# A change to a kernel

A Trainium2 kernel in raw Bass. Each change is traced through the code before it is run; then its result is given, and at the end why.

## The inputs

From the reference program:

~~~python
D_MODEL = 1024
BATCH = 1
SEQ = 1024
DEPTH = 1
DEC_BATCH = 8
DEC_SEQ = 8
PAST_LEN = 1024
PAGE_SIZE = 128
D_RNN = D_MODEL
N_RNN_BLOCKS = 8
RNN_BLOCK = D_RNN // N_RNN_BLOCKS
CONV_W = 4
RG_C = 8.0
N_HEADS = 8
HEAD_DIM = 64
KV_DIM = 2 * HEAD_DIM
D_ATTN = N_HEADS * KV_DIM
D_FF = 3 * D_MODEL
FFN_CONV_W = 3
N_BUCKETS = 32
MAX_DISTANCE = 128
Q_BLOCK = 128
EPS = 1e-6
D_IN = D_RNN + 3 * D_ATTN + 2 * D_MODEL
kernel_name = 'hawk_diffattn_gated_merge_convffn_step'
~~~

The reference program's inputs, by name, type and shape:

~~~text
x_prompt: float32 [1, 1024, 1024]
x_sample: float32 [8, 8, 1024]
cache_k: float32 [1, 80, 128, 8, 128]
cache_v: float32 [1, 80, 128, 8, 128]
page_table: int32 [8, 8]
state_rglru_h: float32 [1, 8, 1024]
state_rglru_conv: float32 [1, 8, 3, 1024]
state_ffn_conv: float32 [1, 8, 2, 6144]
w_in: float32 [1, 1024, 6144]
conv_w: float32 [1, 4, 1024]
conv_b: float32 [1, 1024]
rg_w_a: float32 [1, 8, 128, 128]
rg_b_a: float32 [1, 1024]
rg_w_x: float32 [1, 8, 128, 128]
rg_b_x: float32 [1, 1024]
rg_a_param: float32 [1, 1024]
lambda_q1: float32 [1, 64]
lambda_k1: float32 [1, 64]
lambda_q2: float32 [1, 64]
lambda_k2: float32 [1, 64]
subln_g: float32 [1, 128]
rel_bias: float32 [32, 8]
w_out: float32 [1, 1024, 1024]
norm_attn: float32 [1, 1024]
norm_ffn: float32 [1, 1024]
w_up: float32 [1, 1024, 6144]
ffn_conv_w: float32 [1, 3, 6144]
ffn_conv_b: float32 [1, 6144]
w_down: float32 [1, 3072, 1024]
norm_final: float32 [1024]
~~~

## The kernel

This version passes the check below. Parts that the changes do not touch are left out, as marked.

~~~python
import math
from contextlib import ExitStack, contextmanager
import numpy as np
import concourse.bass as bass
from concourse import mybir
F32 = mybir.dt.float32
F32R = mybir.dt.float32r
I32 = mybir.dt.int32
ALU = mybir.AluOpType
ACT = mybir.ActivationFunctionType
D = 1024
SEQ = 1024
# ... lines 13 to 20 left out
DFF = 3 * D
# ... lines 22 to 63 left out
def norm_tiles(nc, sb, sem, name, load, gain, dst_hi, dst_lo, ident, ps, NT=9):
# ... lines 65 to 154 left out
def setup(nc, sb, sem, ins, c):
# ... lines 156 to 195 left out
    with nc.Block() as block:
# ... lines 197 to 263 left out
        def _(dve):
# ... lines 265 to 277 left out
            dve.tensor_scalar(ltmp[:, 1:2], ltmp[:, 0:1], -LAMBDA_INIT, None, ALU.add).then_inc(s_nl, 1)
# ... lines 279 to 294 left out
            dve.tensor_scalar(sp_t[:, 2, :], sp_t[:, 1, :], 1.0, None, ALU.add).then_inc(s_w, 1)
            dve.wait_ge(s_ln, 1)
            link(dve.tensor_scalar(sp_t[:, 4, :], sp_t[:, 2, :], -1.0, None, ALU.add))
# ... lines 298 to 301 left out
            link(dve.tensor_tensor(sp_t[:, 4, :], sp_t[:, 4, :], sp_t[:, 0, :], ALU.add))
            link(dve.tensor_tensor(sp_t[:, 4, :], sp_t[:, 4, :], sp_t[:, 1, :], ALU.mult))
            link(dve.tensor_scalar(sp_t[:, 5, :], sp_t[:, 5, :], 0.0, None, ALU.max))
            link(dve.tensor_tensor(sp_t[:, 4, :], sp_t[:, 4, :], sp_t[:, 5, :], ALU.add))
# ... lines 306 to 337 left out
    return next(cc for cc, (off, n) in enumerate(CHUNKS) if off <= t < off + n)
def heads(nc, sb, sem, ins, outs, c):
    ps = c.ps
    ring = [ps[:, 0, :], ps[:, 1, :]]
    S = [ps[:, 2:4, :].rearrange("p a n -> p (a n)"), ps[:, 4:6, :].rearrange("p a n -> p (a n)")]
# ... lines 343 to 361 left out
    E = [sb("E0", [128, SEQ], F32), sb("E1", [128, SEQ], F32)]
# ... lines 363 to 434 left out
    str_done = sem("str_done")
# ... lines 436 to 465 left out
    with nc.Block() as block:
        @block.sync
        def _(sp):
# ... lines 469 to 479 left out
            def body(f, last):
# ... lines 481 to 486 left out
                for s in TURN:
# ... lines 488 to 508 left out
                    if s[0] == "ST":
                        sp.wait_ge(str_done, now(f, 1, 0))
# ... lines 511 to 536 left out
        def _(act):
# ... lines 538 to 549 left out
            def body(f, last):
# ... lines 551 to 556 left out
                for s in TURN:
# ... lines 558 to 655 left out
                    elif s[0] == "ST":
                        act.wait_ge(t_done, cur(f, NTB, TBANK[s]))
                        act.wait_ge(st_out, 64 * f + 64)
                        act.activation(st_rows[:, :], tb[0:NST, 0:128], ACT.Copy).then_inc(str_done, 1)
                        act.wait_ge(str_done, now(f, 1, 0))
# ... lines 661 to 692 left out
        def _(dve):
# ... lines 694 to 711 left out
            def body(f, last):
# ... lines 713 to 718 left out
                for s in TURN:
# ... lines 720 to 759 left out
                    elif s[0] == "P" and s[1] == XR:
# ... lines 761 to 765 left out
                        link(dve.tensor_scalar(xc[:, cc % 2, 0:np_], prompt[0], par("conv_w", 0), par("conv_b"),
                                               ALU.mult, ALU.add))
                        for k in range(1, CONV_W):
                            ins_ = dve.scalar_tensor_tensor(out=xc[:, cc % 2, 0:np_], in0=prompt[k], scalar=par("conv_w", k),
                                                            in1=xc[:, cc % 2, 0:np_], op0=ALU.mult, op1=ALU.add)
                            if k < CONV_W - 1 or cc == 2:
                                link(ins_)
                        if cc == 2:
                            samp = xc[:, cc % 2, np_:n].rearrange("p (b t) -> p b t", b=DEC_B)
                            link(dve.tensor_scalar(samp, xs[:, :, 0:DEC_T], par("conv_w", 0), par("conv_b"),
                                                   ALU.mult, ALU.add))
                            for k in range(1, CONV_W):
                                ins_ = dve.scalar_tensor_tensor(out=samp, in0=xs[:, :, k:k + DEC_T],
                                                                scalar=par("conv_w", k), in1=samp,
                                                                op0=ALU.mult, op1=ALU.add)
# ... lines 781 to 783 left out
                    elif s[0] == "P" and s[1] == GA:
# ... lines 785 to 787 left out
                        link(dve.scalar_tensor_tensor(out=ga[:, off:off + n], in0=mt[:, off:off + n], scalar=1.0,
                                                      in1=ga[:, off:off + n], op0=ALU.add, op1=ALU.mult))
# ... lines 790 to 801 left out
                    elif s[0] == "GE":
                        dve.wait_ge(ta_done, now(f, 1, 0))
                        dve.scalar_tensor_tensor(out=mg[:, :], in0=mg[:, :], scalar=1.0, in1=mt[:, :],
                                                 op0=ALU.add, op1=ALU.mult).then_inc(m2_done, 1)
                    elif s[0] == "GM":
# ... lines 807 to 814 left out
                        link(dve.tensor_tensor(b_s, b_s, tmp8[:, :], ALU.add))
                        link(dve.memset(a_s, 0.0))
                    elif s[0] == "GC":
                        link(dve.tensor_tensor_scan(ga[:, :], aa[:, :], gb[:, :], 0.0, ALU.mult, ALU.add))
# ... lines 819 to 835 left out
                    elif s[0] == "SM":
# ... lines 837 to 848 left out
                        for i in range(2):
                            dve.tensor_tensor_reduce(out=E[i][:, 0:n], in0=S[i][:, 0:n], in1=bias[:, c0:c0 + n],
                                                     scale=1.0, scalar=-3e38, op0=ALU.add, op1=ALU.max,
# ... lines 852 to 858 left out
                        dve.scalar_tensor_tensor(out=E[0][:, 0:n], in0=E[0][:, 0:n], scalar=rden[:, 0:1],
                                                 in1=E[1][:, 0:n], op0=ALU.mult, op1=ALU.add).then_inc(w_done, 1)
# ... lines 861 to 875 left out
                    elif s[0] == "FG":
                        dve.wait_ge(gb_done, now(f, 3, 2))
                        dve.wait_ge(on_done, cur(f, 4, 3))
                        link(dve.scalar_tensor_tensor(out=mg[:, 0:SEQ], in0=gb[:, 0:SEQ], scalar=1.0,
                                                      in1=mg[:, 0:SEQ], op0=ALU.add, op1=ALU.mult))
                        link(dve.scalar_tensor_tensor(out=mg[:, 0:SEQ], in0=ga[:, 0:SEQ], scalar=0.5,
                                                      in1=mg[:, 0:SEQ], op0=ALU.mult, op1=ALU.add))
                        link(dve.tensor_scalar(c.gb_new[:, bass.ds(f, 1), :].rearrange("p a n -> p (a n)"),
                                               gb[:, SEQ:NTOK], 0.5, 0.5, ALU.mult, ALU.add))
# ... lines 885 to 888 left out
        def _(pe):
# ... lines 890 to 892 left out
            def body(f, last):
                for s in TURN:
                    if s[0] == "P":
# ... lines 896 to 901 left out
                        for k in range(KT):
                            for i, (w, x) in enumerate(((w_hi, c.h_hi), (w_hi, c.h_lo), (w_lo, c.h_hi))):
                                last_ = pe.matmul(ring[e % 2][:, 0:n], w[:, g % 3, k, :], x[:, k, off:off + n],
                                                  start=(k == 0 and i == 0), stop=(k == KT - 1 and i == 2))
                        last_.then_inc(ring_done, 1)
                    elif s[0] == "G":
# ... lines 908 to 912 left out
                        for gi, part in enumerate(("r", "i")):
                            e = RING[s + (part,)]
                            ring_free_wait(pe, f, e)
                            for i, (w, x) in enumerate(((rg_hi, xc_hi), (rg_hi, xc_lo), (rg_lo, xc_hi))):
                                last_ = pe.matmul(ring[e % 2][:, 0:n], w[:, gi, :], x[:, cc % 2, 0:n],
                                                  start=(i == 0), stop=(i == 2))
                            last_.then_inc(ring_done, 1)
                    elif s[0] == "TR":
# ... lines 921 to 927 left out
                        for b, n, _ in blocks_of(cc):
                            last_ = pe.transpose(tb[0:n, b:b + 128], kvf[:, slot, b:b + n], c.ident[:, :])
                        last_.then_inc(t_done, 1)
# ... lines 931 to 935 left out
                    elif s[0] == "QK":
# ... lines 937 to 941 left out
                        for i in range(2):
                            part = slice(64 * i, 64 * i + 64)
                            for k0 in range(0, nk, 512):
                                n = min(512, nk - k0)
                                for x, (a, b) in enumerate(((q_hi, k_hi), (q_hi, k_lo), (q_lo, k_hi))):
                                    last_ = pe.matmul(S[i][:, k0:k0 + n], a[part, 128 * j:128 * (j + 1)],
                                                      b[part, k0:k0 + n], start=(x == 0), stop=(x == 2))
                        last_.then_inc(qk_done, 1)
                    elif s[0] == "TW":
# ... lines 951 to 954 left out
                        for b in range(nb):
                            kb = 4 * part + b
                            last_ = pe.transpose(tb[:, 128 * b:128 * (b + 1)], E[0][:, 128 * kb:128 * (kb + 1)],
                                                 c.ident[:, :])
                        last_.then_inc(t_done, 1)
                    elif s[0] == "PV":
# ... lines 961 to 964 left out
                        for kb in range(nkb):
                            if kb == 4:
                                pe.wait_ge(t_free, cur(f, NTB, TBANK[("TW", 2 * p + 1, 1)]))
                            for i, (v, w) in enumerate(((v_hi, wt_hi), (v_lo, wt_hi), (v_hi, wt_lo))):
                                last_ = pe.matmul(ob[:, 0:256], v[:, kb, :], w[:, kb, :],
                                                  start=(kb == 0 and i == 0), stop=(kb == nkb - 1 and i == 2))
                        last_.then_inc(pv_done, 1)
# ... lines 972 to 982 left out
def sampled(nc, sb, sem, ins, outs, c):
# ... lines 984 to 1062 left out
    with nc.Block() as block:
# ... lines 1064 to 1225 left out
        def _(dve):
# ... lines 1227 to 1235 left out
            link(dve.tensor_scalar(sgn[:, 0:1], c.neglam[:, :], -1.0, None, ALU.add))
            link(dve.tensor_tensor(sgn[:, 1:2], sgn[:, 0:1], sel[:, NS:NS + 1], ALU.mult))
            link(dve.tensor_scalar(sgn[:, 1:2], sgn[:, 1:2], 1.0, None, ALU.add))
# ... lines 1239 to 1249 left out
            def body(b, u):
# ... lines 1251 to 1274 left out
                if has(b, 0):
# ... lines 1276 to 1279 left out
                    dve.tensor_tensor_reduce(out=P[:, :].rearrange("p (a n) -> p a n", a=3), in0=S3,
                                             in1=sbias[:, :].rearrange("p (a n) -> p a n", a=3), scale=1.0,
                                             scalar=-3e38, op0=ALU.add, op1=ALU.max,
# ... lines 1283 to 1302 left out
            dve.tensor_tensor(mf, mf, of, ALU.add).then_inc(mgn_done, 1)
def out_projection(nc, sb, sem, ins, c):
# ... lines 1305 to 1340 left out
    with nc.Block() as block:
# ... lines 1342 to 1398 left out
        def _(dve):
# ... lines 1400 to 1413 left out
            def body(t, u):
# ... lines 1415 to 1426 left out
                if not (isinstance(t, int) and t > 8):
# ... lines 1428 to 1431 left out
                    dve.tensor_tensor(x2, x2, ps[0:n, 2 * u:2 * u + 2, :].rearrange("p a n -> p (a n)"),
                                      ALU.add).then_inc(x2_done, 1)
# ... lines 1434 to 1453 left out
                            for i, (m, w) in enumerate(((m_hi, w_hi), (m_hi, w_lo), (m_lo, w_hi))):
                                last = pe.matmul(ps[0:n, 2 * u + hf, :], m[:, u, k, 0:n], w[:, k, cols],
                                                 start=(k == 0 and i == 0), stop=(k == KT - 1 and i == 2))
                    last.then_inc(mm_done, 1)
                if not (isinstance(t, int) and t == 0):
                    s, v = t - 1, 1 - u
                    n = NS if isinstance(t, int) and t == 9 else 128
                    pe.wait_ge(xn_done, s + 1)
                    pe.wait_ge(h2lo_done, 2 * s + 2)
                    for q in range(2):
                        for k in range(4):
                            last = pe.transpose(ps[:, 4 + 2 * v + q, 128 * k:128 * k + n],
                                                xn[0:n, v, 512 * q + 128 * k:512 * q + 128 * (k + 1)],
                                                c.ident[0:n, 0:n])
                        last.then_inc(t_done, 1)
            all_turns(pe, body)
GF = 3
NG = DFF // 128 // GF
NT = 9
NUP = 6 * GF
def mixer(nc, sb, sem, ins, outs, c):
    ps = c.ps
    raw = sb("f_raw", [128, 3, KT, 128], F32)
    w_hi = sb("f_w_hi", [128, 2, KT, 128], F32R)
    w_lo = sb("f_w_lo", [128, 2, KT, 128], F32R)
    d_hi = sb("d_hi", [128, GF, D], F32R)
    d_lo = sb("d_lo", [128, GF, D], F32R)
    a_hi = sb("a_hi", [128, GF, NTOK], F32R)
    a_lo = sb("a_lo", [128, GF, NTOK], F32R)
    gl = sb("gl", [128, NTOK], F32)
    yc = sb("yc", [128, 3, 384], F32)
    carry = sb("f_carry", [128, 2, 2], F32)
    fst = sb("y_st", [128, NT, 3], F32)
    eps = sb("y_eps", [128, 1], F32)
    yn = [raw[:, u, :, :].rearrange("p k n -> p (k n)") for u in range(3)]
    gain = gl[:, 0:D]
    junk = yc[:, :, :].rearrange("p a n -> p (a n)")[:, 0:D]
    g_in = sem("y_g_in")
    eps_set = sem("y_eps_set")
    ssq_done = sem("y_ssq_done")
    std_done = sem("y_std_done")
    inv_done = sem("y_inv_done")
    yn_done = sem("y_yn_done")
    y_out = [sem(f"y_out{u}") for u in range(3)]
    yp, ys = flat(outs["y_prompt"]), flat(outs["y_sample"])
    fprm = sb("fprm", [128, 2, DFF // 128, FROW], F32)
    NST = (FCONV_W - 1) * (1 + DEC_B)
    stc = sb("f_stc", [128, 2 * GF, NST], F32)
    st_rows = sb("f_st_rows", [NST, 2, 128 * GF], F32)
    prm = sb("f_prm", [128, 2, FROW], F32)
    raw_in = [sem(f"f_raw_in{u}") for u in range(3)]
    prm_in = sem("f_prm_in")
    prm_done = sem("f_prm_done")
    whi_done = sem("f_whi_done")
    wlo_done = sem("f_wlo_done")
    dhi_done = sem("dhi_done")
    dlo_done = sem("dlo_done")
    up_done = sem("up_done")
    y_done = sem("f_y_done")
    cv_done = sem("cv_done")
    gl_done = sem("gl_done")
    av_done = sem("av_done")
    ahi_done = sem("ahi_done")
    alo_done = sem("alo_done")
    stc_done = sem("f_stc_done")
    st_t = sem("f_st_t")
    pe_settled = sem("f_pe_settled")
    sp_settled = sem("f_sp_settled")
    str_done = sem("f_str_done")
    st_out = sem("f_st_out")
    dn_done = sem("dn_done")
    add_done = sem("add_done")
    chain = sem("f_chain")
    LINKS = c.mixer_links
    w_up = ins["w_up"].rearrange("o (k p) n -> p (o k) n", p=128)
    w_dn = ins["w_down"].rearrange("o (k p) n -> p (o k) n", p=128)
    turn = []
    for j in range(GF):
        for p in range(2):
            for cc in range(3):
# ... lines 1534 to 1541 stand in the diff
                    turn.append(("DW", GF - 1))
    raws = [s for s in turn if s[0] in ("W", "DW")]
    NRAW = len(raws)
    def all_turns(eng, body):
        body(0)
        with eng.Fori(1, NG - 1) as f:
            body(f)
        body(NG - 1)
    def first(f):
        return isinstance(f, int) and f == 0
    def last_(f):
        return isinstance(f, int) and f == NG - 1
    def wait_before(eng, semaphore, f, per, i, back):
        if not (first(f) and i - back < 0):
            eng.wait_ge(semaphore, per * f + i - back + 1)
    with nc.Block() as block:
        @block.sync
        def _(sp):
            sp.dma_start(fprm[:, :, :, :], c.fprm_dram.rearrange("p (a k r) -> p a k r", a=2, r=FROW))\
              .then_inc(prm_in, 16)
            def load(f, r):
                kind, i = raws[r % NRAW]
                f = f + r // NRAW
                if kind == "W":
                    f = f + i // (2 * GF)
                    i = i % (2 * GF)
                    col = 128 * GF * f + (128 * (i // 2) + DFF * (i % 2))
                    sp.dma_start(raw[:, (r + 1) % 3, :, :], w_up[:, :, bass.ds(col, 128)])\
                      .then_inc(raw_in[(r + 1) % 3], 16)
                else:
                    sp.dma_start(raw[:, (r + 1) % 3, :, :].rearrange("p k n -> p (k n)"),
                                 w_dn[:, bass.ds(GF * f + i, 1), :].rearrange("p a n -> p (a n)"))\
                      .then_inc(raw_in[(r + 1) % 3], 16)
            sp.dma_start(raw[:, 0, :, :], w_up[:, :, 0:128]).then_inc(raw_in[0], 16)
            load(0, 0)
            load(0, 1)
            def store_states(f):
                sp.wait_ge(str_done, f + 1)
                sp.sem_inc(sp_settled, 1)
                for p in range(2):
                    col = 128 * GF * f + DFF * p
                    sp.dma_start(flat(outs["ffn_conv_prompt"])[:, bass.ds(col, 128 * GF)],
                                 st_rows[0:2, p, :]).then_inc(st_out, 16)
                    sp.dma_start(flat(outs["ffn_conv_sample"])[:, bass.ds(col, 128 * GF)],
                                 st_rows[2:NST, p, :]).then_inc(st_out, 16)
            def body(f):
                r = 0
                for s in turn:
                    if s[0] in ("W", "DW"):
                        if not (last_(f) and (r + 2 >= NRAW or raws[r + 2] == ("W", 2 * GF))):
                            kind, i = raws[r - 1] if r > 0 else ("W", 0) if first(f) else ("DW", -1)
                            if kind == "W":
                                sp.wait_ge(wlo_done, 2 * GF * f + i + 1)
                            else:
# ... lines 1596 to 1602 stand in the diff
            sp.dma_start(gain, broadcast_row(ins["norm_final"], 128)).then_inc(g_in, 16)
            for t in range(NT):
                sp.wait_ge(yn_done, t + 1)
                if t < NT - 1:
                    sp.dma_start(yp[128 * t:128 * (t + 1), :], yn[t % 3]).then_inc(y_out[t % 3], 16)
                else:
                    sp.dma_start(ys[:, :], yn[t % 3][0:NS]).then_inc(y_out[t % 3], 16)
            store_states(NG - 1)
            for u in range(3):
                sp.wait_ge(y_out[u], 48)
            sp.wait_ge(st_out, 64 * NG)
        def raw_wait(eng, f, r):
# ... lines 1615 to 1624 stand in the diff
                        pe.wait_ge(add_done, 2 * NT * f + e + 1)
                        if e == 0 and not first(f):
                            pe.wait_ge(str_done, f)
                        for j in range(GF):
                            for i, (a, w) in enumerate(((a_hi, d_hi), (a_hi, d_lo), (a_lo, d_hi))):
                                l_ = pe.matmul(ps[0:n, 6 + e % 2, :], a[:, j, 128 * t:128 * t + n],
# ... lines 1631 to 1636 stand in the diff
                for i in range(2 * GF):
                    l_ = pe.transpose(ps[0:NST, 6 + i % 2, 128 * (i // 2):128 * (i // 2 + 1)], stc[:, i, :],
                                      c.ident[:, :])
                l_.then_inc(st_t, 1)
            def body(f):
                e = 0
                for s in turn:
                    if s[0] == "U":
                        j, p, cc = s[1:]
                        off, n = CHUNKS[cc]
                        if cc == 0:
                            pe.wait_ge(wlo_done, 2 * GF * f + 2 * j + p + 1)
                        wait_before(pe, cv_done, f, NUP, e, 6)
                        for k in range(KT):
                            for i, (w, x) in enumerate(((w_hi, c.h2_hi), (w_hi, c.h2_lo), (w_lo, c.h2_hi))):
                                l_ = pe.matmul(ps[:, e % 6, 0:n], w[:, p, k, :], x[:, k, off:off + n],
                                               start=(k == 0 and i == 0), stop=(k == KT - 1 and i == 2))
# ... lines 1654 to 1662 stand in the diff
            def split_up(f, i, r):
                raw_wait(act, f, r)
                if not (first(f) and i < 2):
                    act.wait_ge(up_done, NUP * f + 3 * (i - 1))
                act.activation(w_hi[:, i % 2, :, :], raw[:, (r + 1) % 3, :, :], ACT.Copy).then_inc(whi_done, 1)
            split_up(0, 0, -1)
            def state_rows(f):
                act.wait_ge(st_t, f + 1)
                if not first(f):
                    act.wait_ge(st_out, 64 * f)
                act.activation(st_rows[:, :, :], ps[0:NST, 6:8, 0:128 * GF], ACT.Copy).then_inc(str_done, 1)
            def finish(f, e):
                j, p, cc = e // 6, e // 3 % 2, e % 3
                off, n = CHUNKS[cc]
                if p == 0:
                    act.wait_ge(cv_done, NUP * f + e + 1)
                    wait_before(act, av_done, f, 3 * GF, 3 * j + cc, 3)
                    act.activation(gl[:, off:off + n], yc[:, e % 3, 0:n], ACT.Gelu_apprx_tanh)\
# ... lines 1681 to 1688 stand in the diff
                e = r = 0
                for s in turn:
                    if s[0] == "W":
# ... lines 1692 to 1698 stand in the diff
                        raw_wait(act, f, r)
                        if j == 0 and not first(f):
                            act.wait_ge(dn_done, 2 * NT * f)
                        act.activation(d_hi[:, j, :], raw[:, (r + 1) % 3, :, :].rearrange("p k n -> p (k n)"),
                                       ACT.Copy).then_inc(dhi_done, 1)
                        r += 1
                    elif s[0] == "U":
                        j, p, cc = s[1:]
                        off, n = CHUNKS[cc]
                        act.wait_ge(up_done, NUP * f + e + 1)
                        act.wait_ge(prm_done, 2 * GF * f + 2 * j + p + 1)
                        if p == 1:
                            act.wait_ge(gl_done, 3 * GF * f + 3 * j + cc + 1)
                        else:
                            wait_before(act, av_done, f, 3 * GF, 3 * j + cc, 3)
                            wait_before(act, ahi_done, f, 3 * GF, 3 * j + cc, 3)
                            wait_before(act, alo_done, f, 3 * GF, 3 * j + cc, 3)
                        act.activation(yc[:, e % 3, 0:n], ps[:, e % 6, 0:n], ACT.Identity,
                                       bias=prm[:, p, FCONV_W:FCONV_W + 1],
                                       scale=prm[:, p, FCONV_W - 1:FCONV_W]).then_inc(y_done, 1)
                        if e > 0:
                            finish(f, e - 1)
                        elif not first(f):
                            finish(f - 1, NUP - 1)
                        e += 1
            all_turns(act, body)
            finish(NG - 1, NUP - 1)
            act.wait_ge(eps_set, 1)
            act.wait_ge(alo_done, 3 * GF * NG)
            for t in range(NT):
                n = NS if t == NT - 1 else 128
                act.wait_ge(add_done, 2 * NT * (NG - 1) + 2 * t + 4)
                act.activation(junk[0:n], c.x2[0:n, t, :], ACT.Square, accum_out=fst[0:n, t, 0:1])\
                   .then_inc(ssq_done, 1)
                act.wait_ge(ssq_done, t + 1)
                act.activation(fst[0:n, t, 1:2], fst[0:n, t, 0:1], ACT.Sqrt, bias=eps[0:n, :], scale=1.0 / D)\
                   .then_inc(std_done, 1)
            state_rows(NG - 1)
        @block.vector
        def _(dve):
            dve.sem_inc(add_done, 2)
            dve.memset(eps[:, :], EPS).then_inc(eps_set, 1)
            dve.wait_ge(prm_in, 16)
            def norm(t):
                n = NS if t == NT - 1 else 128
                dve.wait_ge(std_done, t + 1)
                dve.reciprocal(fst[0:n, t, 2:3], fst[0:n, t, 1:2]).then_inc(inv_done, 1)
                dve.wait_ge(inv_done, t + 1)
                if t >= 3:
# ... lines 1748 to 1755 stand in the diff
                        x2 = c.x2[0:n, t, 512 * hf:512 * (hf + 1)]
                        dve.wait_ge(dn_done, 2 * NT * f + e + 1)
                        dve.tensor_tensor(x2, x2, ps[0:n, 6 + e % 2, :], ALU.add).then_inc(add_done, 1)
                    if last_(f) and t == 0:
# ... lines 1760 to 1766 stand in the diff
                dve.tensor_tensor(w_lo[:, i % 2, :, :], raw[:, (r + 1) % 3, :, :], w_hi[:, i % 2, :, :].bitcast(F32),
                                  ALU.subtract).then_inc(wlo_done, 1)
            split_up(0, 0, -1)
            def low_part(f, e):
                j, p, cc = e // 6, e // 3 % 2, e % 3
                off, n = CHUNKS[cc]
                if p == 1:
                    dve.wait_ge(ahi_done, 3 * GF * f + 3 * j + cc + 1)
                    dve.tensor_tensor(a_lo[:, j, off:off + n], yc[:, e % 3, 0:n],
                                      a_hi[:, j, off:off + n].bitcast(F32), ALU.subtract).then_inc(alo_done, 1)
            def body(f):
                n_ = [0]
                def link(ins_):
                    n_[0] += 1
                    ins_.then_inc(chain, 1)
                    dve.wait_ge(chain, LINKS * f + n_[0])
                e = m = r = 0
                for s in turn:
                    if s[0] == "W":
                        if not (s[1] == 2 * GF and last_(f)):
                            split_up(f, s[1], r)
                        r += 1
                    elif s[0] == "DW":
                        j = s[1]
                        dve.wait_ge(dhi_done, GF * f + j + 1)
                        dve.tensor_tensor(d_lo[:, j, :], raw[:, (r + 1) % 3, :, :].rearrange("p k n -> p (k n)"),
# ... lines 1793 to 1799 stand in the diff
                        np_ = PROMPT_OF[cc]
                        x = ps[:, e % 6, :]
                        y = yc[:, e % 3, :]
                        w = [prm[:, p, k:k + 1] for k in range(FCONV_W)]
                        if cc == 0:
                            if not (first(f) and 2 * j + p < 2):
                                dve.wait_ge(y_done, NUP * f + 3 * (2 * j + p - 1))
                            dve.tensor_copy(prm[:, p, :], fprm[:, p, bass.ds(GF * f + j, 1), :]
                                            .rearrange("p a n -> p (a n)")).then_inc(prm_done, 1)
                            dve.wait_ge(prm_done, 2 * GF * f + 2 * j + p + 1)
                        dve.wait_ge(y_done, NUP * f + e + 1)
                        link(dve.scalar_tensor_tensor(out=y[:, 1:np_], in0=x[:, 0:np_ - 1], scalar=w[1],
                                                      in1=y[:, 1:np_], op0=ALU.mult, op1=ALU.add))
                        link(dve.scalar_tensor_tensor(out=y[:, 2:np_], in0=x[:, 0:np_ - 2], scalar=w[0],
                                                      in1=y[:, 2:np_], op0=ALU.mult, op1=ALU.add))
                        if cc > 0:
                            old = carry[:, (cc - 1) % 2, :]
                            link(dve.scalar_tensor_tensor(out=y[:, 0:2], in0=old, scalar=w[0], in1=y[:, 0:2],
                                                          op0=ALU.mult, op1=ALU.add))
                            link(dve.scalar_tensor_tensor(out=y[:, 0:1], in0=old[:, 1:2], scalar=w[1],
                                                          in1=y[:, 0:1], op0=ALU.mult, op1=ALU.add))
                        if cc < 2:
                            link(dve.tensor_copy(carry[:, cc % 2, :], x[:, np_ - 2:np_]))
                        else:
                            xs = x[:, np_:n].rearrange("p (b t) -> p b t", b=DEC_B)
                            ys = y[:, np_:n].rearrange("p (b t) -> p b t", b=DEC_B)
                            state = prm[:, p, FCONV_W + 1:FROW].rearrange("p (b t) -> p b t", b=DEC_B)
                            for out_, in_, k in ((ys[:, :, 1:], xs[:, :, 0:DEC_T - 1], 1),
                                                 (ys[:, :, 2:], xs[:, :, 0:DEC_T - 2], 0),
                                                 (ys[:, :, 0:2], state, 0), (ys[:, :, 0:1], state[:, :, 1:2], 1)):
                                link(dve.scalar_tensor_tensor(out=out_, in0=in_, scalar=w[k], in1=out_,
                                                              op0=ALU.mult, op1=ALU.add))
                            if m == 0 and not first(f):
                                dve.wait_ge(st_t, f)
                            link(dve.tensor_copy(stc[:, m, 0:2], x[:, np_ - 2:np_]))
                            dve.tensor_copy(stc[:, m, 2:NST].rearrange("p (b t) -> p b t", b=DEC_B),
                                            xs[:, :, DEC_T - 2:DEC_T]).then_inc(stc_done, 1)
                            dve.wait_ge(stc_done, 2 * GF * f + m + 1)
                            m += 1
                        dve.sem_inc(cv_done, 1)
                        if p == 1:
                            dve.wait_ge(gl_done, 3 * GF * f + 3 * j + cc + 1)
                            dve.tensor_tensor(y[:, 0:n], y[:, 0:n], gl[:, off:off + n], ALU.mult).then_inc(av_done, 1)
                        if e > 0:
                            low_part(f, e - 1)
                        elif not first(f):
                            low_part(f - 1, NUP - 1)
                        e += 1
# ... lines 1848 to 1854 stand in the diff
          "norm_ffn", "w_up", "ffn_conv_w", "ffn_conv_b", "w_down", "norm_final"]
OUTPUTS = [("y_prompt", (1, SEQ, D)), ("y_sample", (DEC_B, DEC_T, D)),
           ("k_rows_prompt", (1, 1, SEQ, H, KV)), ("v_rows_prompt", (1, 1, SEQ, H, KV)),
           ("k_rows_sample", (1, DEC_B, DEC_T, H, KV)), ("v_rows_sample", (1, DEC_B, DEC_T, H, KV)),
           ("rglru_h_prompt", (1, 1, D)), ("rglru_h_sample", (1, DEC_B, D)),
           ("rglru_conv_prompt", (1, 1, CONV_W - 1, D)), ("rglru_conv_sample", (1, DEC_B, CONV_W - 1, D)),
           ("ffn_conv_prompt", (1, 1, FCONV_W - 1, 2 * DFF)),
           ("ffn_conv_sample", (1, DEC_B, FCONV_W - 1, 2 * DFF))]
class Shared:
    pass
def build(nc, ins, outs):
    c = Shared()
    c.bias_rows_dram = nc.dram_tensor("bias_rows_dram", (H, NU), F32, kind="Internal").ap()
    c.bias_tiles_dram = nc.dram_tensor("bias_tiles_dram", (H, 128, BW), F32, kind="Internal").ap()
    c.fprm_dram = nc.dram_tensor("fprm_dram", (128, 2 * DFF // 128 * FROW), F32, kind="Internal").ap()
    c.sbias_dram = nc.dram_tensor("sbias_dram", (1, 128, NKEYS), F32, kind="Internal").ap()
    c.merged_dram = nc.dram_tensor("merged_dram", (H, 128, NTOK), F32, kind="Internal").ap()
    with ExitStack() as whole:
        def scope(stack):
            return lambda name, shape, dt: stack.enter_context(nc.sbuf_tensor(name, shape, dt))
        @contextmanager
        def semaphores():
            with ExitStack() as stack:
                mine = []
                def sem(name):
                    mine.append(stack.enter_context(nc.semaphore(name)))
                    return mine[-1]
                yield sem
                with nc.Block() as block:
                    @block.gpsimd
                    def _(pool):
                        for s in mine:
                            pool.sem_clear(s)
        sb = scope(whole)
        c.ps = whole.enter_context(nc.psum_tensor("ps", [128, 8, 512], F32))
        c.tiles_out = whole.enter_context(nc.semaphore("tiles_out"))
        c.ident = sb("ident", [128, 128], F32)
        c.ones = sb("ones", [128, 128], F32)
        c.prm = sb("prm", [128, KT, NROW + 1], F32)
        c.gsub = sb("gsub", [128, 1], F32)
        c.gsub_half = sb("gsub_half", [128, 1], F32)
        c.neglam = sb("neglam", [128, 1], F32)
        c.mixer_links = MIXER_LINKS
        c.links = (DVE_LINKS_HEADS, ACT_LINKS_HEADS)
        with ExitStack() as part, semaphores() as sem:
            setup(nc, scope(part), sem, ins, c)
        upto_merge = ExitStack()
        c.q_new = scope(upto_merge)("q_new", [128, H, NS], F32)
        c.k_new = scope(upto_merge)("k_new", [128, H, NS], F32)
        c.gb_new = scope(upto_merge)("gb_new", [128, H, NS], F32)
        with ExitStack() as part:
            c.h_hi = scope(part)("h_hi", [128, KT, NTOK], F32R)
            c.h_lo = scope(part)("h_lo", [128, KT, NTOK], F32R)
            xp = flat(ins["x_prompt"])
            xsm = flat(ins["x_sample"])
            def load(eng, t, dst):
                if isinstance(t, int):
                    return eng.dma_start(dst, xsm[:, :])
                return eng.dma_start(dst, xp[bass.ds(128 * t, 128), :])
            with ExitStack() as inner, semaphores() as sem:
                norm_tiles(nc, scope(inner), sem, "n1", load, ins["norm_attn"], c.h_hi, c.h_lo, c.ident, c.ps)
            with ExitStack() as inner, semaphores() as sem:
                heads(nc, scope(inner), sem, ins, outs, c)
        with ExitStack() as part, semaphores() as sem:
            sampled(nc, scope(part), sem, ins, outs, c)
        upto_merge.close()
        with ExitStack() as part:
            c.x2 = scope(part)("x2", [128, NT, D], F32)
            c.h2_hi = scope(part)("h2_hi", [128, KT, NTOK], F32R)
            c.h2_lo = scope(part)("h2_lo", [128, KT, NTOK], F32R)
            with ExitStack() as inner, semaphores() as sem:
                out_projection(nc, scope(inner), sem, ins, c)
            with ExitStack() as inner, semaphores() as sem:
                mixer(nc, scope(inner), sem, ins, outs, c)
MIXER_LINKS = 102
DVE_LINKS_HEADS = 56
ACT_LINKS_HEADS = 8
def kernel(**inputs):
    import concourse.bacc as bacc
    from concourse.bass_utils import run_bass_kernel_spmd
# ... lines 1935 to 1947 left out
~~~

## The check

Each version is built for the chip and then run in the instruction-level simulator with its race detector on. The run must end, and the outputs must be finite and agree with the reference within bounds. A version can fail by a data race, a semaphore race, a deadlock, NaN or inf, wrong values, a read of memory that it has not written, or a refusal by the build. The simulator fills memory that was never written with NaN and refuses most reads of bytes that still belong to an earlier tile. The race detector takes semaphore waits and drains, with what follows from them, as order. Queue order serves between TensorE's matmuls and transposes, except in the row-tile case below; on another engine it does not order a compute instruction's write after an earlier compute instruction's read, whatever the distance. It also counts as data races, when nothing orders them, two engines on one PSUM bank and 32-partition quadrant, reads included; two matmuls from different row tiles of one tiling mode into one bank and quadrant; and two Pool instructions in which different Q7 cores both read or both write the same 16 partitions, the cores being counted from each operand's start partition. A wait on an engine's compute instruction covers its earlier compute instructions. Most reads of SBUF or PSUM bytes last written under another tensor's name are refused, padding included.

## Change 1, to the kernel above

~~~diff
--- before.py
+++ after.py
@@ -1534,8 +1534,8 @@
                 if cc == 0:
                     turn.append(("W", 2 * j + p + 1))
                 turn.append(("U", j, p, cc))
-                if j == 0 and p == 0 and cc == 1:
-                    turn.append(("DN",))
+                if (p, cc) in ((0, 1), (0, 2), (1, 0)) and j == 0:
+                    turn.append(("DN", 3 * p + cc - 1))
                 if j > 0 and p == 0 and cc == 1:
                     turn.append(("DW", j - 1))
                 if j == GF - 1 and p == 1 and cc == 1:
@@ -1596,7 +1596,7 @@
                                 sp.wait_ge(dlo_done, GF * f + i + 1)
                             load(f, r + 2)
                         r += 1
-                    if s[0] == "DN" and not first(f):
+                    if s == ("DN", 2) and not first(f):
                         store_states(f - 1)
             all_turns(sp, body)
             sp.wait_ge(av_done, 3 * GF * NG)
@@ -1615,10 +1615,10 @@
             eng.wait_ge(raw_in[(r + 1) % 3], 16 * (NRAW // 3) * f + 16 * ((r + 1) // 3) + 16)
         @block.tensor
         def _(pe):
-            def down(f):
-                pe.wait_ge(alo_done, 3 * GF * (f + 1))
+            def down(f, third):
+                pe.wait_ge(alo_done, 3 * GF * (f + 1) - 2 + third)
                 pe.wait_ge(dlo_done, GF * (f + 1))
-                for t in range(NT):
+                for t in range(3 * third, 3 * third + 3):
                     n = NS if t == NT - 1 else 128
                     for hf in range(2):
                         e = 2 * t + hf
@@ -1631,6 +1631,8 @@
                                                w[:, j, 512 * hf:512 * (hf + 1)],
                                                start=(j == 0 and i == 0), stop=(j == GF - 1 and i == 2))
                         l_.then_inc(dn_done, 1)
+                if third < 2:
+                    return
                 pe.wait_ge(stc_done, 2 * GF * (f + 1))
                 pe.wait_ge(add_done, 2 * NT * (f + 1) + 2)
                 pe.sem_inc(pe_settled, 1)
@@ -1654,9 +1656,10 @@
                         l_.then_inc(up_done, 1)
                         e += 1
                     elif s[0] == "DN" and not first(f):
-                        down(f - 1)
+                        down(f - 1, s[1])
             all_turns(pe, body)
-            down(NG - 1)
+            for third in range(3):
+                down(NG - 1, third)
         @block.scalar
         def _(act):
             act.wait_ge(prm_in, 16)
@@ -1681,8 +1684,8 @@
                        .then_inc(gl_done, 1)
                 else:
                     act.wait_ge(av_done, 3 * GF * f + 3 * j + cc + 1)
-                    if j == 0 and cc == 0 and not first(f):
-                        act.wait_ge(dn_done, 2 * NT * f)
+                    if j == 0 and not first(f):
+                        act.wait_ge(dn_done, 2 * NT * (f - 1) + 6 * cc + 6)
                     act.activation(a_hi[:, j, off:off + n], yc[:, e % 3, 0:n], ACT.Copy)\
                        .then_inc(ahi_done, 1)
             def body(f):
@@ -1692,7 +1695,7 @@
                         if not (s[1] == 2 * GF and last_(f)):
                             split_up(f, s[1], r)
                         r += 1
-                    elif s[0] == "DN" and not first(f):
+                    elif s == ("DN", 2) and not first(f):
                         state_rows(f - 1)
                     elif s[0] == "DW":
                         j = s[1]
@@ -1748,8 +1751,8 @@
                     dve.wait_ge(y_out[t % 3], 16 * (t // 3))
                 dve.scalar_tensor_tensor(out=yn[t % 3][0:n], in0=c.x2[0:n, t, :], scalar=fst[0:n, t, 2:3],
                                          in1=gain[0:n], op0=ALU.mult, op1=ALU.mult).then_inc(yn_done, 1)
-            def add(f):
-                for t in range(NT):
+            def add(f, third):
+                for t in range(3 * third, 3 * third + 3):
                     n = NS if t == NT - 1 else 128
                     for hf in range(2):
                         e = 2 * t + hf
@@ -1760,7 +1763,7 @@
                         dve.wait_ge(g_in, 16)
                     if last_(f) and t > 0:
                         norm(t - 1)
-                if last_(f):
+                if last_(f) and third == 2:
                     norm(NT - 1)
             def split_up(f, i, r):
                 dve.wait_ge(whi_done, 2 * GF * f + i + 1)
@@ -1793,7 +1796,7 @@
                                           d_hi[:, j, :].bitcast(F32), ALU.subtract).then_inc(dlo_done, 1)
                         r += 1
                     elif s[0] == "DN" and not first(f):
-                        add(f - 1)
+                        add(f - 1, s[1])
                     elif s[0] == "U":
                         j, p, cc = s[1:]
                         off, n = CHUNKS[cc]
@@ -1848,7 +1851,8 @@
                 assert n_[0] == LINKS, ("MIXER_LINKS", n_[0])
             all_turns(dve, body)
             low_part(NG - 1, NUP - 1)
-            add(NG - 1)
+            for third in range(3):
+                add(NG - 1, third)
 INPUTS = ["x_prompt", "x_sample", "cache_k", "cache_v", "page_table", "state_rglru_h", "state_rglru_conv",
           "state_ffn_conv", "w_in", "conv_w", "conv_b", "rg_w_a", "rg_b_a", "rg_w_x", "rg_b_x", "rg_a_param",
           "lambda_q1", "lambda_k1", "lambda_q2", "lambda_k2", "subln_g", "rel_bias", "w_out", "norm_attn",
~~~

### Trace

1. The diff, in order.
 - `turn`: the single `("DN",)` after `U(0,0,1)` becomes `("DN", 0)`, `("DN", 1)`, `("DN", 2)` after `U(0,0,1)`, `U(0,0,2)`, `U(0,1,0)`.
 - SP: `store_states(f - 1)` moves to `("DN", 2)`; touches `str_done`, `sp_settled`, `st_out`.
 - PE `down(f, third)`: new `alo_done` threshold, three tiles per call, PSUM banks 6 and 7, `dn_done`. The tail with `stc_done`, `add_done`, the state transposes and `st_t` runs only for third 2.
 - PE `body` and epilogue: calls by third.
 - ACT `finish`: `dn_done` threshold per chunk before `a_hi`, j = 0.
 - ACT: `state_rows(f - 1)` moves to `("DN", 2)`.
 - DVE `add(f, third)`: three tiles of `c.x2` per call; final `norm` only in third 2.
 - DVE `body` and epilogue: calls by third.

2. Turn order by hand, GF = 3, NG = 24 / 3 = 8. With `3 * p + cc - 1`, (0,1) gives 0, (0,2) gives 1, (1,0) gives 2. The start of a turn is W1, U(0,0,0), U(0,0,1), DN0, U(0,0,2), DN1, W2, U(0,1,0), DN2, U(0,1,1), and so on. Every engine walks this list. DN items act only when `not first(f)`, so f = 1 is the first trip that uses them.

3. Are the low parts ready for each third? The threshold is `3 * GF * (f + 1) - 2 + third`, which for `down(0, ...)` gives 7, 8, 9. The three increments for j = 2 are numbers 7, 8, 9, for chunks 0, 1, 2. Number 9 comes from `low_part(f - 1, NUP - 1)` on DVE at e = 0 of f = 1, inside U(0,0,0), before DN0. All three waits are therefore met in the body. In the epilogue, `low_part(NG - 1, NUP - 1)` precedes the adds. `CHUNKS` is left out, so whether tiles 0 to 2 are exactly chunk 0 is not printed; in the body it makes no difference, since the wait for each U(0,0,1) follows all low parts on DVE.

4. Do banks 6 and 7 alternate safely over the thirds? PE waits `add_done >= 18 * f + e + 1`, with 2 added at the start. For e = 6 (third 1, f = 0) it needs 7, which is add number 5, that is e = 4, the last user of bank 6. The numbering carries across calls because e = 2t + hf. The `str_done` wait at e == 0 sits in third 0 and protects bank 6 from the earlier `state_rows`. This closes.

5. Is `a_hi` overwritten before a third has read it? For j = 0 the wait is `2 * NT * (f - 1) + 6 * cc + 6`. At f = 1 it gives 6, 12, 18, the counts after thirds 0, 1, 2 of `down(0, ...)`. `a_lo` follows `ahi_done` on DVE, so it inherits that order. For j > 0, ACT has already passed 18. `d_hi` still waits `dn_done >= 18 * f`. If the chunks are 384, 384, 320, each third reads only its own chunk. Sound on that layout.

6. Who orders the reuse of `stc`? DVE in U(j,p,2) writes `stc[:, m, ...]`, guarded by:
`if m == 0 and not first(f): dve.wait_ge(st_t, f)`.
The first cc = 2 item of a turn is U(0,0,2), where m = 0. Formerly the whole DN item came before it; now only DN0 does. At f = 1 DVE there waits for `st_t >= 1`.

7. Who raises `st_t` to 1? The only printed increment is `l_.then_inc(st_t, 1)` in `down`, after `if third < 2: return`. So it belongs to `down(0, 2)` in DN2 of trip f = 1. Just before the transposes PE executes `pe.wait_ge(add_done, 2 * NT * (f + 1) + 2)`, which for `down(0, 2)` is 20. That means all 18 adds of turn 0 plus the starting 2.

8. Can `add_done` reach 20 while DVE stands in U(0,0,2)? DVE has completed `add(0, 0)`, six adds, so `add_done` is 8. `add(0, 1)` is in DN1 and `add(0, 2)` in DN2, both later in the same DVE program. PE meanwhile: DN0 done (`dn_done` 6), U(0,0,2) done if its banks are free, then DN1. There e = 6 needs 7 and e = 7 needs 8; both pass. e = 8 needs `add_done >= 9`, which only `add(0, 1)` supplies. PE stops at `dn_done` 8, `add_done` 8.

9. Is there another route out? The `st_t` wait value is `f` = 1 and the semaphore starts at 0 (cleared by the pool block; the name is used only here). No printed line increments it in turn 0, where DN is skipped by `not first(f)`. ACT's `state_rows(0)` waits for `st_t >= 1`, so it cannot help; SP's `store_states(0)` needs `str_done` after that. Hence DVE waits on PE's tail, and PE waits on DVE's later adds. The Trainium skill's overview says engines have separate instruction streams meeting only by semaphores, and its PSUM page calls the VectorE queue strict FIFO, so the later adds cannot overtake the wait. The cycle holds on every schedule.

10. Would the cycle exist with a wait one turn lower? In trip f the value f demands f increments, and after DN2 of trip f - 1 the count is f - 1, so the wait really demands this trip's DN2. The same cycle would occur in a middle trip, f = 4 (4 wanted, 3 present), and at f = 7.

11. Remaining places. `add`'s final `norm(NT - 1)` and `norm(t - 1)` at t = 3 and 6 carry across thirds: norms 0 to 8 once each. `LINKS` counts `link` calls, and `add` has none. No new operand or allocation appears, so the build has nothing new of legality or space; semaphore thresholds accept expressions in `f`, as the old ones did.

12. Weighing: no unordered access was found before the block. The accesses of trip 0 are unchanged, and those of trip 1 up to U(0,0,2) are the old ones for tiles 0 to 2. The certain fault is the cycle DVE `wait_ge(st_t, 1)` in U(0,0,2), PE DN2 behind `add_done`, DVE `add(0, 1)` and `add(0, 2)` behind the wait. The forecast is a hang in the mixer's second turn.

Verdict before the run: it deadlocks (chance of passing: 2 in 100).

### Result

The version deadlocked.

~~~text
DeadlockException: Deadlock detected!
simulate(): machine quiescent with 24 timeline(s) still parked — deadlock:
  core 0 I-10665: parked on SemWait { wait: SyncWait { sync_type: semaphore, id: 134, ant_name: Some("add_done"), wait_mode: sem_ge_reg, wait_value: None, wait_reg: Some("PE_tmp_10662") }, receive_overhead_ns: 29 }
  core 0 I-12279: parked on SemWait { wait: SyncWait { sync_type: semaphore, id: 112, ant_name: Some("up_done"), wait_mode: sem_ge_reg, wait_value: None, wait_reg: Some("Activation_tmp_12275") }, receive_overhead_ns: 4 }
  core 0 I-13158: parked on SemWait { wait: SyncWait { sync_type: semaphore, id: 104, ant_name: Some("f_st_t"), wait_mode: sem_ge_reg, wait_value: None, wait_reg: Some("DVE_DVE_all_turns_fori_13018_i_snap_13021") }, receive_overhead_ns: 7 }
[cut]
~~~

## Trying a fix

Steps 6 to 9 found this: PE I-10665 is parked on `add_done`, DVE I-13158 on `f_st_t`, and Activation I-12279 on `up_done` behind PE; the rest is cut. The state transposes must finish within DN0, with `state_rows` freeing banks 6 and 7 before third 1.

~~~diff
--- before.py
+++ after.py
@@ -1624,6 +1624,6 @@
                         e = 2 * t + hf
                         pe.wait_ge(add_done, 2 * NT * f + e + 1)
-                        if e == 0 and not first(f):
-                            pe.wait_ge(str_done, f)
+                        if e == 6:
+                            pe.wait_ge(str_done, f + 1)
                         for j in range(GF):
                             for i, (a, w) in enumerate(((a_hi, d_hi), (a_hi, d_lo), (a_lo, d_hi))):
@@ -1632,8 +1632,8 @@
                                                start=(j == 0 and i == 0), stop=(j == GF - 1 and i == 2))
                         l_.then_inc(dn_done, 1)
-                if third < 2:
+                if third > 0:
                     return
                 pe.wait_ge(stc_done, 2 * GF * (f + 1))
-                pe.wait_ge(add_done, 2 * NT * (f + 1) + 2)
+                pe.wait_ge(add_done, 2 * NT * f + 8)
                 pe.sem_inc(pe_settled, 1)
                 for i in range(2 * GF):
@@ -1696,5 +1696,5 @@
                             split_up(f, s[1], r)
                         r += 1
-                    elif s == ("DN", 2) and not first(f):
+                    elif s == ("DN", 0) and not first(f):
                         state_rows(f - 1)
                     elif s[0] == "DW":
@@ -1737,5 +1737,6 @@
                 act.activation(fst[0:n, t, 1:2], fst[0:n, t, 0:1], ACT.Sqrt, bias=eps[0:n, :], scale=1.0 / D)\
                    .then_inc(std_done, 1)
-            state_rows(NG - 1)
+                if t == 2:
+                    state_rows(NG - 1)
         @block.vector
         def _(dve):
~~~

`st_t` now needs only the six adds of DN0, so DVE passes U(0,0,2). The new `str_done` wait at e = 6 keeps both banks until ACT has read them. The main risk is the epilogue: `norm(0)` must precede the adds of tile 2, and add 6 needs `str_done`, so `state_rows` fits after ACT's t = 2. That order closes by hand; a hidden race in left-out lines remains possible. Chance of passing: 90 in 100.

The patched version passed the check.

The run confirms the new order in the simulator, epilogue included; the patched version was not run on a chip. The patch cures the cycle and keeps all three thirds. It adds an order: PE's third 1 now waits for ACT's `state_rows` of the same turn. "Add 6" in the forecast is the add with e = 6, number 7 of its turn. No run tested the moved epilogue call alone.

## Why change 1 failed

The deciding rule comes from the code: each engine runs `turn` in its own order, so the increment that a wait needs must not depend on that engine's later items. Before the change, the whole DN item, adds and state transposes included, stood before U(0,0,2) and kept this rule.

A chip would hang too (not run): the debugging page of the Trainium skill names unsatisfiable semaphore waits as a cause.

The trace in hindsight. The forecast was right, and by the real cause. Steps 6 to 9 decided it, step 8 naming PE's very wait; its counts 8, 7, 8 and 9 recount correctly.

Step 3 gives a false reason where it says "in the body it makes no difference, since the wait for each U(0,0,1) follows all low parts on DVE": PE's wait there is `cv_done` at least 18 + 1 - 6 + 1 = 14, reached in turn 0 at e = 13, and DN0 asks `alo_done` for 7 only.

Steps 3 and 5 rested on `CHUNKS`, left out. The deadlock settles nothing about that; the patched version keeps those thresholds and passed, so in the simulator they hold.

To carry over. When a block that both consumes data and signals a buffer free is split across a loop's items, check that nothing the signal depends on, directly or through another engine's waits, comes after the wait for that signal in the waiting engine's own order.
